# A change to a kernel

A Trainium2 kernel in raw Bass. Each change is traced through the code before it is run; then its result is given, and at the end why.

## The inputs

From the reference program:

~~~python
D_MODEL = 1024
BATCH = 1
SEQ = 1024
DEPTH = 1
DEC_BATCH = 8
DEC_SEQ = 1
PAST_LEN = 1024
PAGE_SIZE = 128
N_META = 16
D_RWKV = D_MODEL // 2
RWKV_HEAD = 64
H_RWKV = D_RWKV // RWKV_HEAD
LORA_DECAY = 64
LORA_A = 64
LORA_GATE = 128
D_FOX = D_MODEL // 2
FOX_HEAD = 64
H_FOX = D_FOX // FOX_HEAD
D_FF = 4 * D_MODEL
Q_BLOCK = 128
D_SHIFT = 3 * D_RWKV + LORA_DECAY + LORA_A + LORA_GATE
D_FOX_IN = 3 * D_FOX + H_FOX
D_GATES = 2 * D_MODEL
D_IN = D_SHIFT + D_FOX_IN + D_GATES
RMS_EPS = 1e-6
GN_EPS = 64e-5
kernel_name = 'rwkv7_fox_gated_hybrid_step'
~~~

The reference program's inputs, by name, type and shape:

~~~text
x_prompt: float32 [1, 1024, 1024]
x_sample: float32 [8, 1, 1024]
state_shift: float32 [1, 8, 1792]
state_wkv: float32 [1, 8, 8, 64, 64]
cache_k: float32 [1, 80, 128, 8, 64]
cache_v: float32 [1, 80, 128, 8, 64]
cache_logf: float32 [1, 80, 128, 8]
page_table: int32 [8, 8]
meta_tokens: float32 [16, 1024]
norm_mix: float32 [1, 1024]
w_in: float32 [1, 1024, 5384]
mu_shift: float32 [1, 1792]
w0: float32 [1, 512]
w_decay_up: float32 [1, 64, 512]
a0: float32 [1, 512]
w_a_up: float32 [1, 64, 512]
w_g_up: float32 [1, 128, 512]
k_k: float32 [1, 512]
k_a: float32 [1, 512]
r_k: float32 [1, 8, 64]
ln_x_w: float32 [1, 512]
ln_x_b: float32 [1, 512]
b_forget: float32 [1, 8]
w_br_rwkv: float32 [1, 512, 1024]
w_br_fox: float32 [1, 512, 1024]
w_out: float32 [1, 1024, 1024]
norm_ffn: float32 [1, 1024]
w_ffn_up: float32 [1, 1024, 4096]
w_ffn_down: float32 [1, 4096, 1024]
norm_final: float32 [1024]
~~~

## The kernel

This version passes the check below. Parts that the changes do not touch are left out, as marked.

~~~python
from contextlib import ExitStack
import numpy as np
import concourse.bass as bass
from concourse import mybir
from concourse.alu_op_type import AluOpType as ALU
F32 = mybir.dt.float32
F32R = mybir.dt.float32r
I32 = mybir.dt.int32
ACT = mybir.ActivationFunctionType
AX = mybir.AxisListType
P = 128
D = 1024
KT = D // P
T_META, SEQ, DEC = 16, 1024, 8
TP = T_META + SEQ
TS = TP + DEC
TT = 1050
NG, G = 3, TT // 3
C = 104
NC = TP // C
HD = 64
NH = 8
HP = NH // 2
# ... lines 24 to 29 left out
C_ID, C_ONE, C_BLK, C_SUF = 0, 128, 256, 384
# ... lines 31 to 33 left out
N_LV = 7
C_ALL = C_LV + N_LV * C
V_NM, V_NF, V_NL, V_MU, V_W0, V_A0, V_KK, V_KA, V_RK, V_LW, V_LB, V_EPS, V_GEPS, V_BF = (
    0, 8, 16, 24, 38, 42, 46, 50, 54, 58, 62, 66, 67, 68)
V_ALL = 70
# ... lines 39 to 47 left out
NS = 8
# ... lines 49 to 52 left out
        self.eng, self.sem, self.base, self.n = eng, sem, 0, 0
# ... lines 54 to 65 left out
        self.sem, self.names, self.next = sem, names, 0
    def after(self, c, name):
        return c * len(self.names) + (self.names.index(name) + 2)
    def before(self, c):
        return c * len(self.names) + 1
    def done(self, ins, name):
        assert self.names[self.next] == name, (self.names[self.next], name)
        self.next = (self.next + 1) % len(self.names)
        ins.then_inc(self.sem, 1)
def build(nc, A):
    with ExitStack() as ctx:
# ... lines 77 to 81 left out
        PS = ctx.enter_context(nc.psum_tensor("ps", [P, 8, 512], F32))
# ... lines 83 to 92 left out
        def keep_tensor(name, *dims):
# ... lines 94 to 96 left out
        cst = keep_tensor("constants", C_ALL)
# ... lines 98 to 104 left out
        par = keep_tensor("params", V_ALL)
# ... lines 106 to 126 left out
            def take(self, *dims):
                n = 1
                for d in dims:
                    n *= d
                v = view(self.at, *dims)
                self.at += n
                assert self.at <= self.end, (self.at, self.end)
                return v
        XT = view(ar, KT, TT)
# ... lines 136 to 140 left out
        ident = cst[:, C_ID:C_ID + P]
        ones = cst[:, C_ONE:C_ONE + P]
        blk = cst[:, C_BLK:C_BLK + P]
# ... lines 144 to 233 left out
        def act_rms(act, n):
            rstd = norms[n][2]
            for g in range(NG):
                act.wait_ge(ssum_ready[n], g + 1)
                act.activation(rstd[:, g * G:(g + 1) * G], norm_out(n, g), ACT.Ln, scale=1.0 / D,
                               bias=par[:, V_EPS:V_EPS + 1]).then_inc(rms_ready[n], 1)
            act.wait_ge(rms_ready[n], NG)
            act.activation(rstd, rstd, ACT.Exp, scale=-0.5).then_inc(rms_ready[n], 1)
        def dve_add_square(dve, n, k, slot):
# ... lines 243 to 246 left out
            dve.tensor_tensor(sqsum, sqsum, sq[:, slot], ALU.add).then_inc(sq_added, 1)
# ... lines 248 to 262 left out
            def run(self, n=None):
                for s, g, i, k in self.left[:n]:
                    m = NG * s + g
                    at = slice(g * G, (g + 1) * G)
                    if i == 0:
                        if g == 0 and self.ns:
                            self.pe.wait_ge(wf_done[s], self.v - V_FOX0)
                        elif g == 0:
                            self.pe.wait_ge(w_in[s], 16 * self.v + 16)
                        self.pe.wait_ge(sub_read, 2 * NG * self.v + (m + 1 - 2 * NG * V_FOX0))
                    if m == 0 and self.first is not None and k < NS:
                        self.pe.wait_ge(self.first, k + 1)
                    out, w = PS[:, 6 + m % 2, 0:G], W[:, s, k * P:(k + 1) * P]
                    if k < self.ns:
                        wl_ = WL[:, s, k * P:(k + 1) * P]
                        self.pe.matmul(out, fill_w(s, k), HF[k][:, at], start=(i == 0), stop=False)
                        self.pe.matmul(out, fill_w(s, k), HL[:, k, at], start=False, stop=False)
                        last = self.pe.matmul(out, wl_, HF[k][:, at], start=False, stop=(i == KT - 1))
                    else:
                        last = self.pe.matmul(out, w, HT[:, k, at], start=(i == 0), stop=(i == KT - 1))
                    if i == KT - 1:
                        last.then_inc(unit_done if g == NG - 1 else sub_done, 1)
                self.left = self.left[n:] if n is not None else []
        def act_fill(act, v, m, dst):
# ... lines 287 to 291 left out
            act.copy(dst, PS[:, 6 + m % 2, 0:G]).then_inc(sub_read, 1)
# ... lines 293 to 339 left out
        r_att.at = ar + 6 * HP * C
# ... lines 341 to 410 left out
        Lc, Lm = r_ch.take(HP, C), r_ch.take(HP, C)
        E1, E2, E3 = r_ch.take(HP, C), Lm, r_ch.take(HP, C)
        AR = r_ch.take(HP, 2, C)
        Kc, Bc, Vc = r_ch.take(HP, C), r_ch.take(HP, C), r_ch.take(HP, C)
        Kn, BGc, Bn, Vn = r_ch.take(512), r_ch.take(2 * HP, C), r_ch.take(512), r_ch.take(512)
        HB, HR = 64, C - 64
        Xm, XTr, XTF = r_ch.take(NH, HB), r_ch.take(NH, HB), r_ch.take(NH, C)
        r_c2 = r_ch
        MK = r_c2.take(NH, 2, C)
        MB = r_c2.take(NH, 2, C)
        T1 = r_c2.take(NH, HB)
        Bm = r_c2.take(NH, HB), r_c2.take(NH, HB)
        identP = r_c2.take(HB)
# ... lines 424 to 431 stand in the diff
        y_at = SB_COLS - HP * TT
        hf_b = own("fill_high_b", y_at, NS - NSA, TT, dtype=F32R)
        HF = [hf_a[:, k] if k < NSA else hf_b[:, k - NSA] for k in range(NS)]
        wfb_at = y_at + -(-(NS - NSA) * TT // 8) * 8
        YTc = view(wfb_at + (NS - 4) * P, HP, C)
# ... lines 437 to 450 left out
        def fill_split_high(act, i, s):
            act.wait_ge(w_in[s], 16 * i + 16 * (V_FOX0 + 1))
            for k0, k1, t in WF[s]:
                last = act.copy(t, W[:, s, k0 * P:k1 * P])
            last.then_inc(wf_high[s], 1)
        def fill_split_low(dve, i, s):
            dve.wait_ge(wf_high[s], i)
            for k0, k1, t in WF[s]:
# ... lines 459 to 482 stand in the diff
        ds_var = sem("ds_var")
        o_pe, o_done = sem("o_pe"), sem("o_done")
        r_ds = Region(ar, ar_end - ar)
        r_ds.take(6 * HP * C + 2 * TT)
        dS = r_ds.take(DEC // 2, NH, HD)
# ... lines 488 to 498 left out
        r_ds.at = r_f.at
# ... lines 500 to 509 left out
        def sflat(bank, n, c0=0):
# ... lines 511 to 513 left out
        def _(sp):
# ... lines 515 to 524 left out
            sp.dma_start(par, A["par"]).then_inc(par_in, 16)
# ... lines 526 to 568 left out
            def load_bg(c):
                sp.wait_ge(ch_pool.sem, ch_pool.before(c))
                here = slice(c * C, (c + 1) * C) if isinstance(c, int) else bass.ds(c * C, C)
                sp.dma_start(BGc, bg_dram[:, :, here]).then_inc(bg_in, 16)
            def keep_y(c):
                sp.wait_ge(ch_pool.sem, ch_pool.before(c))
                here = slice(c * C, (c + 1) * C) if isinstance(c, int) else bass.ds(c * C, C)
                sp.dma_start(y_dram[:, :, here], YTc).then_inc(y_stored, 16)
            def sp_chunk(c, gates, more, lf_of):
                if more:
                    sp.wait_ge(ch_dve.sem, ch_dve.after(c, "a"))
                    sp.wait_ge(ch_act.sem, ch_act.after(c, "v"))
# ... lines 581 to 609 left out
                sp_chunk(c, False, True, c)
            with sp.Fori(C_FOX, DEC) as c:
                sp_chunk(c, True, True, c)
            sp_chunk(NC - 2, True, True, None)
            sp_chunk(NC - 1, True, False, None)
# ... lines 615 to 620 stand in the diff
                sp.dma_start(samp_dram[:, :, p * P:(p + 1) * P].rearrange("k b c -> b k c"),
                             d_nat[p * DEC:(p + 1) * DEC]).then_inc(ds_store, 16)
            sp.wait_ge(ds_store, 16 * HP)
            def spread(dst, kind):
                for e in range(2):
                    sp.dma_start(dst[e * HD:(e + 1) * HD].rearrange("p b h k -> p (b h k)"),
                                 samp_dram[kind, e * (DEC // 2):(e + 1) * (DEC // 2), :]
                                 .rearrange("b n -> (b n)").partition_broadcast(HD)).then_inc(ds_load, 16)
            keep_y(NC)
            sp.wait_ge(sp_stored, 16)
            for dst, kind in ((dKK, 1), (dW, 0), (dB, 2), (dK, 3)):
                spread(dst, kind)
# ... lines 633 to 662 left out
            for r in range(HP):
# ... lines 664 to 667 left out
                if r == 0:
                    load_nc(1)
                    sp.wait_ge(y_stored, 16 * (NC + 1))
# ... lines 671 to 726 left out
        def _(pe):
# ... lines 728 to 788 left out
            for p in range(HP):
                if p:
                    pe.wait_ge(lora_read, 2 * p)
                for g in range(NG):
                    for m in range(2):
                        rows = slice(m * HD, (m + 1) * HD)
# ... lines 795 to 804 left out
            for p in range(HP):
# ... lines 806 to 808 left out
                for g in range(NG):
                    last = pe.matmul(PS[:, 3 * (p % 2) + g, 0:G], blk, prk[p][:, g * G:(g + 1) * G], start=True,
                                     stop=True)
                last.then_inc(krk_done, 1)
                if p < 2:
                    gate_low(10 + 2 * p + (p > 0), 13 + 2 * p)
# ... lines 815 to 825 stand in the diff
                    pe.wait_ge(steps.sem, steps.after(c, name))
                def natural(src, bank, name):
                    for p in range(HP):
                        last = pe.transpose(PS[0:C, bank, p * P:(p + 1) * P], src[:, p], ident)
                    ch_pe.done(last, name)
                def vcols(h):
                    at = h % HP * P + h // HP * HD
                    return slice(at, at + HD)
                def hrows(h):
                    return slice(h // HP * HD, (h // HP + 1) * HD)
                def by_halves(bank, j, lhs, rhs, h=None):
                    at = slice(j * HB, (j + 1) * HB)
                    a = lhs[:, (bank % 2) * 4 + j]
                    b = rhs if h is None else rhs[:, h]
                    pe.matmul(PS[top, bank, at], a[top], b[top], start=True, stop=True)
# ... lines 841 to 852 stand in the diff
                wait(ch_dve, "b")
                natural(Bc, 1, "nat_b")
                natural(Vc, 3, "nat_v")
                wait(ch_dve, "a")
                for i in range(2):
                    for m, src, bank in (("k", Kc, 4), ("b", Bc, 0)):
                        if i:
                            wait(ch_dve, f"mask_{m}0")
                        elif m == "b":
                            wait(ch_act, "nat_k")
                            wait(ch_dve, "nat_b")
                        for j in range(2):
                            for e in range(2):
                                rows, p = slice(e * HD, (e + 1) * HD), 2 * i + j
                                last = pe.matmul(PS[0:C, bank + e, j * 2 * C:(j + 1) * 2 * C], src[rows, p],
                                                 AR[rows, p].rearrange("p a b -> p (a b)"), start=True,
                                                 stop=True)
                        ch_pe.done(last, f"prod_{m}{i}")
                    fill.run(2)
# ... lines 872 to 882 stand in the diff
                for lv in LEVELS[:-1]:
                    for q in range(2):
                        if q == 0:
                            pe.wait_ge(ch_pool.sem, ch_pool.after(c, f"bm_{lv}_low"))
                        if lv > 1:
                            wait(ch_dve, f"x_{lv - 1}_{q}_x")
# ... lines 889 to 918 stand in the diff
                for q in range(2):
                    wait(ch_act, f"t1_{lv}_{q}")
# ... lines 921 to 964 stand in the diff
            for kind in range(5):
                pe.transpose(PS[0:HP * DEC, kind // 4, kind % 4 * P:(kind % 4 + 1) * P],
                             d_col[:, kind].rearrange("p a b -> p (a b)"), ident)
            for half in range(2):
                last = pe.matmul(PS[half * HD:(half + 1) * HD, 3, 0:HP * DEC], ident[:, (1 - half) * HD:(2 - half) * HD],
# ... lines 970 to 980 left out
            for v in range(V_GATE0 + (NC - C_FOX), V_BR0 - 1):
                gates = Filler(pe, v, NS)
                if v == V_BR0 - 2:
                    gates.run(NG * KT)
                    pe.wait_ge(ds_dve, 3)
                    pe.transpose(PS[0:BH, 2, 0:P], dU.rearrange("p b h -> p (b h)"), ident).then_inc(ds_pe, 1)
# ... lines 987 to 1014 left out
            def pe_bias():
# ... lines 1016 to 1026 left out
                for g in range(4):
                    for half in range(2):
                        for s in range(2):
                            rows = slot(lfp[:, 4 * half + g], s)
                            if g:
                                pe.matmul(quarter(half, s, 0, g), rows, ones4[:, 0:g], start=False, stop=False,
                                          skip_group_check=True)
                            pe.matmul(quarter(half, s, g, 1), rows, suf.unsqueeze(1), start=False, stop=(g == 3),
                                      skip_group_check=True)
                for half in range(2):
                    last = pe.matmul(PS[half * HD:(half + 1) * HD, 6, O_OWN:O_OWN + 2],
                                     qkd.rearrange("p b h -> p (b h)"), ones[:, 0:2], start=True, stop=True,
                                     skip_group_check=True)
                last.then_inc(da_ready, 1)
            def pe_swap(src, at):
                for half in range(2):
                    last = pe.matmul(PS[half * HD:(half + 1) * HD, 6, at:at + 2],
                                     ident[:, (1 - half) * HD:(2 - half) * HD], src, start=True, stop=True,
                                     skip_group_check=True)
                last.then_inc(da_ready, 1)
            def pe_weights():
# ... lines 1048 to 1050 left out
                pe.matmul(PS[:, 6, O_OT:O_OT + DEC * NH], ones, da_dg, start=True, stop=True,
                          skip_group_check=True).then_inc(da_ready, 1)
            def pe_values(r):
# ... lines 1054 to 1056 left out
                for g in range(4):
                    for s in range(2):
                        for half in range(2):
                            m, at = 32 * (2 * s + half), 32 * (2 * half + s)
                            last = pe.matmul(PS[m:m + 32, 7, :], da_pT[:, g, at:at + 32],
                                             Vp[s][:, 4 * half + g, 0:NH * HD], start=(g == 0), stop=(g == 3),
                                             skip_group_check=True)
# ... lines 1064 to 1140 left out
            pe.wait_ge(vt_read, NC)
# ... lines 1142 to 1225 left out
        def _(act):
# ... lines 1227 to 1230 left out
            for k in range(KT):
                act.wait_ge(x_in[k], 16)
                act.activation(H0[0][:, k], HT[:, k, :], ACT.Identity,
                               scale=par[:, V_NM + k:V_NM + k + 1]).then_inc(h0_hi, 1)
# ... lines 1235 to 1251 left out
            for p in range(HP):
                act.activation(YT[:, p, :], YT[:, p, :], ACT.Exp, scale=-0.5).then_inc(kinv_made, 1)
# ... lines 1254 to 1257 left out
            act.copy(g3(f_part), grp(0)).then_inc(f_kept, 1)
            act.wait_ge(mixed, RW_T)
            act.activation(RW[:, 13, :], RW[:, 13, :], ACT.Sigmoid).then_inc(pa, 1)
            def gate_kept(n0, n1):
                for n in range(n0, n1):
                    p, g = divmod(n, NG)
                    act.wait_ge(gt_done, n + 1)
                    if p < HP:
                        act.copy(GT[:, p, g * G:(g + 1) * G], PS[:, 6 + n % 2, 0:G]).then_inc(gt_read, 1)
                    else:
                        act.activation(lfT[0:NH, g * G:(g + 1) * G], PS[0:NH, 6 + n % 2, 0:G], ACT.Identity,
                                       bias=par[0:NH, V_BF:V_BF + 1]).then_inc(gt_read, 1)
            for p in range(HP):
                for m, dst, par0 in ((0, LW, V_W0), (1, BB, V_A0)):
                    act.wait_ge(lora_done, 2 * p + m + 1)
                    act.activation(g3(dst[:, p]), grp(m), ACT.Sigmoid,
                                   bias=par[:, par0 + p:par0 + p + 1]).then_inc(lora_read, 1)
# ... lines 1275 to 1292 left out
            act.sem_inc(ch_act.sem, 1)
# ... lines 1294 to 1298 left out
            def act_chunk(c, gates, early=True):
# ... lines 1300 to 1302 left out
                    else:
                        s, g = divmod(m, NG)
                        act_fill(act, c + V_FOX0, m, FX[:, bass.ds(2 * c + s, 1), g * G:(g + 1) * G]
                                 .rearrange("p o n -> p (o n)"))
                def wait(steps, name):
# ... lines 1308 to 1313 stand in the diff
                ch_act.done(act.activation(E1, Lc, ACT.Exp, scale=-E_HALF), "e1")
                ch_act.done(act.activation(E3, Lc, ACT.Exp, scale=E_HALF), "e3")
                wait(ch_dve, "lm")
                ch_act.done(act.activation(E2, Lm, ACT.Exp, scale=-E_HALF), "e2")
                out(0)
                out(1)
                wait(ch_pe, "nat_k")
                ch_act.done(act.copy(Kn[0:C], PS[0:C, 0, :]), "nat_k")
# ... lines 1322 to 1328 stand in the diff
                for lv in LEVELS:
                    for q in range(2):
# ... lines 1331 to 1338 stand in the diff
                        fill_split_high(act, c + 1, 0)
                    if not early:
                        if lv == 1:
                            act.wait_ge(bg_stored, 16 * 2 * HP)
                        for k in (lv - 1, lv + 1) if lv + 1 >= NSA else (lv - 1,):
                            act.copy(HF[k], HT[:, k, :]).then_inc(hf_made, 1)
                wait(ch_pe, "u")
# ... lines 1346 to 1363 stand in the diff
            with act.Fori(1, C_FOX) as c:
                act_chunk(c, False)
            with act.Fori(C_FOX, NC - 1) as c:
                act_chunk(c, True)
            act_chunk(NC - 1, True)
            act.wait_ge(ch_pe.sem, ch_pe.before(NC))
            act.wait_ge(ds_pe, 1)
            act.copy(d_nat[0:HP * DEC].rearrange("p k c -> p (k c)"),
                     PS[0:HP * DEC, 0:2, :].rearrange("p a b -> p (a b)")[:, 0:5 * P]).then_inc(ds_act, 1)
            act.wait_ge(sp_stored, 16)
            act.wait_ge(ch_pool.sem, ch_pool.before(NC))
# ... lines 1375 to 1377 left out
            act.activation(f_t[0:NH], f_t[0:NH], ACT.Ln,
                           bias=cst[0:NH, C_ONE:C_ONE + 1]).then_inc(f_read, 1)
# ... lines 1380 to 1399 left out
            rows = slice(0, DEC // 2 * NH)
            order(act.activation(dst4[rows, 2, 0:2], dst4[rows, 1, 0:2], ACT.Ln, scale=1.0 / HD,
                                 bias=par[rows, V_GEPS:V_GEPS + 1]))
            act.activation(dst4[rows, 3, 0:2], dst4[rows, 2, 0:2], ACT.Exp, scale=-0.5).then_inc(ds_act, 1)
            gate_pair(PV_GATE - 1, range(NG))
            act.wait_ge(ds_pe, 3)
            for p in range(HP):
                act.activation(YD[:, p, 0:DEC], PS[:, 3, p * DEC:(p + 1) * DEC], ACT.Identity,
                               scale=par[:, V_LW + p:V_LW + p + 1],
                               bias=par[:, V_LB + p:V_LB + p + 1]).then_inc(ds_act, 1)
            gate_pair(PV_GATE - 1, range(NG, 2 * NG), more=False)
            def v_out(ts):
                for t in ts:
                    act.wait_ge(vt_ready, t + 1)
                    act.copy(vnat[0:C, t, :], PS[0:C, 4 + t % 2, :]).then_inc(vt_read, 1)
            def exps(u):
                i = u // HN
                for x, (qt, s0) in enumerate(chains(u)):
                    for e in range(2):
                        last = tt_last[u, x, e]
                        act.wait_ge(tt_done, last[0])
                        part = Sm[u % 3][0:C, e, s0:s0 + qt + 1].rearrange("p b t -> p (b t)")
# ... lines 1422 to 1454 left out
            for k in range(HP):
                act.copy(YS[0][:, k], YT[:, k, :]).then_inc(yh_made, 1)
            act_split(act, V_BR0, 1, of=BRO)
            act.wait_ge(da_step, 11)
            for k in range(HP):
                act.copy(FOXS[0][:, k], FX[:, k, :]).then_inc(fh_made, 1)
# ... lines 1461 to 1470 left out
            for k in range(KT):
# ... lines 1472 to 1474 left out
                act.activation(HS[0][:, k], XT[:, k, :], ACT.Identity,
                               scale=par[:, V_NF + k:V_NF + k + 1]).then_inc(h_hi, 1)
# ... lines 1477 to 1502 left out
            sums, rstd = norms[2][0][:, 1], norms[2][2]
# ... lines 1504 to 1507 left out
            def end_log(g):
                act.wait_ge(ssum_ready[2], g + 1)
                act.activation(rstd[:, g * G:(g + 1) * G], norm_out(2, g), ACT.Ln, scale=1.0 / D,
                               bias=par[:, V_EPS:V_EPS + 1]).then_inc(rms_ready[2], 1)
            def end_exp(g, count):
                act.wait_ge(rms_ready[2], count)
                part = rstd[:, g * G:(g + 1) * G]
                act.activation(part, part, ACT.Exp, scale=-0.5).then_inc(rms_ready[2], 1)
# ... lines 1516 to 1525 left out
        def _(dve):
# ... lines 1527 to 1530 left out
            for k in range(KT):
                dve.wait_ge(x_in[k], 16)
                dve.wait_ge(h0_hi, k + 1)
                dve.scalar_tensor_tensor(H0[1][:, k], HT[:, k, :], par[:, V_NM + k:V_NM + k + 1],
                                         H0[0][:, k].bitcast(F32), ALU.mult, ALU.subtract).then_inc(h0_ready, 1)
# ... lines 1536 to 1547 left out
            def mix_pair(i, more, tiles=range(2)):
                for s in tiles:
# ... lines 1550 to 1562 left out
                    dve.scalar_tensor_tensor(cut(0, TT), mtmp, par[:, bass.ds(2 * i + (V_MU + s), 1)],
                                             cut(0, TT), ALU.mult, ALU.add).then_inc(mixed, 1)
# ... lines 1565 to 1615 left out
            dve.sem_inc(ch_dve.sem, 1)
            def dve_chunk(c, early=True):
                def wait(steps, name):
                    dve.wait_ge(steps.sem, steps.after(c, name))
                def done(ins, name):
                    ch_dve.done(ins, name)
                    dve.wait_ge(ch_dve.sem, ch_dve.after(c, name))
                dve.wait_ge(ch_pe.sem, ch_pe.before(c))
# ... lines 1624 to 1628 left out
                wait(ch_act, "e1")
                done(dve.tensor_tensor(AR[:, :, 1], CH[:, 0], E1, ALU.mult), "r")
                wait(ch_act, "e3")
                done(dve.tensor_tensor(Kc, CH[:, 1], E3, ALU.mult), "k")
                done(dve.tensor_tensor(Bc, CH[:, 5], E3, ALU.mult), "b")
                wait(ch_act, "e2")
                done(dve.tensor_tensor(AR[:, :, 0], CH[:, 4], E2, ALU.mult), "a")
                wait(ch_pe, "nat_b")
                done(dve.tensor_copy(Bn[0:C], PS[0:C, 1, :]), "nat_b")
                wait(ch_pe, "nat_v")
                done(dve.tensor_copy(Vn[0:C], PS[0:C, 3, :]), "nat_v")
                cm = cst[0:C, C_CM:C_CM + 2 * C].unsqueeze(1).unsqueeze(1).to_broadcast([C, 2, 2, 2 * C])
                for i in range(2):
                    for m, dst, bank in (("k", MK, 4), ("b", MB, 0)):
                        wait(ch_pe, f"prod_{m}{i}")
# ... lines 1644 to 1656 left out
                done(blocks_turned(Xm, XTr), "x_init")
                if early:
                    fill_split_low(dve, c, 1)
                def quad(ap, q):
                    return ap[0:C, 4 * q:4 * q + 4].rearrange("p a b -> p (a b)")
                for lv in LEVELS:
                    def moved(bank, part, n):
                        return PS[part, bank, 0:4 * HB].rearrange("p (a b) -> p a b", a=4)[:, :, 0:n]
                    if lv < N_LV - 1:
# ... lines 1666 to 1672 stand in the diff
                        if lv < N_LV - 2:
                            done(blocks_turned(XTr[:, four], Xm[:, four]), f"x_{lv}_{q}_xt")
# ... lines 1675 to 1711 stand in the diff
            for k in range(NS):
                dve.tensor_tensor(HL[:, k], HT[:, k, :], HF[k], ALU.subtract).then_inc(hl_made, 1)
            with dve.Fori(1, NC - 1) as c:
                dve_chunk(c)
            dve_chunk(NC - 1)
            dve.wait_ge(f_read, 2)
            order(dve.tensor_scalar(lfT[0:NH], lfT[0:NH], 0.0, None, ALU.min))
            order(dve.tensor_tensor(lfT[0:NH], lfT[0:NH], f_t[0:NH], ALU.subtract))
            order(dve.memset(f_ones[0:NH], 1.0))
            order(dve.tensor_tensor_scan(f_c[0:NH], f_ones[0:NH], lfT[0:NH, 0:TP], 0.0, ALU.mult, ALU.add))
# ... lines 1722 to 1744 left out
            dve.tensor_tensor(hmr, da_col[:, NH:NH + HP].unsqueeze(2).to_broadcast([P, HP, NH]),
                              da_col[:, 0:NH].unsqueeze(1).to_broadcast([P, HP, NH]), ALU.mult).then_inc(da_step, 1)
# ... lines 1747 to 1750 left out
            dve.wait_ge(ch_pool.sem, ch_pool.before(NC))
# ... lines 1752 to 1767 left out
            dve.tensor_tensor(dS, dS, dT, ALU.add).then_inc(ds_dve, 1)
# ... lines 1769 to 1771 left out
            dve.tensor_reduce(dU, dT, AX.X, ALU.add).then_inc(ds_dve, 1)
            dve.wait_ge(ds_pe, 2)
            rows = slice(0, DEC // 2 * NH)
            def spread(k):
                return dst4[rows, k, 0:2].unsqueeze(2).to_broadcast([DEC // 2 * NH, 2, HD])
# ... lines 1777 to 1785 left out
            dve.tensor_tensor(yn, yn, spread(3), ALU.mult).then_inc(ds_dve, 1)
# ... lines 1787 to 1813 left out
            def scaled(u):
# ... lines 1815 to 1818 left out
                for x, (qt, s0) in enumerate(chains(u)):
                    for e in range(2):
                        part = Sm[u % 3][0:C, e, s0:s0 + qt + 1].rearrange("p b t -> p (b t)")
# ... lines 1822 to 1836 left out
            def dve_decode(u):
                if K_END < u < K_END + 5:
                    dve.wait_ge(pv_done, u - 1)
                if u == K_END:
# ... lines 1841 to 1843 left out
                    dve.tensor_tensor(lft, lft, lfd, ALU.add).then_inc(da_step, 1)
# ... lines 1845 to 1899 left out
            def low_y(k):
                dve.wait_ge(yh_made, k + 1)
                dve.tensor_tensor(YS[1][:, k], YT[:, k, :], YS[0][:, k], ALU.subtract).then_inc(y_split, 1)
# ... lines 1903 to 2102 left out
    par = np.concatenate([cols(inp["norm_mix"][0]), cols(inp["norm_ffn"][0]), cols(inp["norm_final"]),
                          cols(inp["mu_shift"][0]), cols(inp["w0"][0]), cols(inp["a0"][0]), cols(inp["k_k"][0]),
                          cols(inp["k_a"][0]), cols(inp["r_k"][0]), cols(inp["ln_x_w"][0]),
                          cols(inp["ln_x_b"][0]), np.full((P, 1), 1e-6, f), np.full((P, 1), 64e-5, f), bfg,
                          np.zeros((P, 1), f)], 1)
# ... lines 2108 to 2122 left out
    sp = o["o_sp"].reshape(2, HD, HP, HD).transpose(2, 0, 3, 1).reshape(NH, HD, HD)
# ... lines 2124 to 2143 left out
~~~

## The check

Each version is built for the chip and then run in the instruction-level simulator with its race detector on. The run must end, and the outputs must be finite and agree with the reference within bounds. A version can fail by a data race, a semaphore race, a deadlock, NaN or inf, wrong values, a read of memory that it has not written, or a refusal by the build. The simulator fills memory that was never written with NaN and refuses most reads of bytes that still belong to an earlier tile.

## Change 1, to the kernel above

~~~diff
--- before.py
+++ after.py
@@ -424,8 +424,7 @@
         top, low = slice(0, HB), slice(HB, C)
         Zm = r_c2.take(512)
         NU = T1.rearrange("p a b -> p (a b)")
-        Yc = Xm.rearrange("p a b -> p (a b)")
-        gst = r_c2.take(4, NH)
+        ZT, YS_c, SQ_c, RS_c = Lm, E3, Lm, Lc
         St = r_ch.take(HP, HD)
         hf_at = -(-r_ch.at // 8) * 8
         hf_a = own("fill_high", hf_at, NSA, TT, dtype=F32R)
@@ -459,24 +458,25 @@
                 last = dve.tensor_tensor(WL[:, s, k0 * P:k1 * P], W[:, s, k0 * P:k1 * P], t, ALU.subtract)
             last.then_inc(wf_done[s], 1)
         bonus_added = sem("bonus_added")
-        LEVELS = range(1, N_LV)
+        LEVELS, ZN_LV = range(1, N_LV), N_LV - 3
         IN_LEVEL = (0, 0, 0, 8, 2)
         ch_pe = Steps(sem("ch_pe"), ["nat_k", "nat_b", "nat_v"]
                       + [f"prod_{m}{i}" for i in range(2) for m in "kb"] + ["z"]
-                      + [f"{t}_{lv}_{q}" for lv in LEVELS for t in ("t1", *(("t2x",) if lv < N_LV - 1 else ()),
-                                                                    *(("t2",) if lv >= N_LV - 2 else ()))
-                         for q in range(2)]
-                      + ["u", "y", "s", "yt"])
+                      + [x for lv in LEVELS for t in ("t1", *(("zn",) if lv == ZN_LV else ()),
+                                                      *(("t2x",) if lv < N_LV - 1 else ()),
+                                                      *(("t2",) if lv >= N_LV - 2 else ()))
+                         for x in ([t] if t == "zn" else [f"{t}_{lv}_{q}" for q in range(2)])]
+                      + ["u", "y", "s", "mean", "var"])
         ch_act = Steps(sem("ch_act"), ["v", "e1", "e3", "e2", "nat_k", "z"]
-                       + [f"t1_{lv}_{q}" for lv in LEVELS for q in range(2)]
-                       + ["nu", "ln", "rstd"] + [f"y_{p}" for p in range(HP)])
+                       + [x for lv in LEVELS for x in [f"t1_{lv}_{q}" for q in range(2)] + ["zn"] * (lv == ZN_LV)]
+                       + ["nu", "y", "ln", "rstd"] + [f"y_{p}" for p in range(HP)])
         ch_dve = Steps(sem("ch_dve"), [f"scan_{p}" for p in range(HP)] + ["lm", "r", "k", "b", "a", "nat_b", "nat_v"]
                        + [f"mask_{m}{i}" for i in range(2) for m in "kb"] + ["bm_0_top", "bm_0_low", "xt_init", "x_init"]
                        + [f"x_{lv}_{q}_{t}" for lv in LEVELS
                           for t, q in (([("x", 0), ("x", 1)] if lv < N_LV - 1 else [])
                                        + [(t, q) for q in range(2)
                                           for t in (("xt", "xl") if lv == N_LV - 2 else ("xt",))])]
-                       + ["sum", "mean", "state_sum", "state", "center", "sq", "var", "norm"])
+                       + ["center", "sq", "state_sum", "state", "norm"])
         ch_pool = Steps(sem("ch_pool"), [f"bm_{lv}_{b}" for lv in LEVELS[:-1] for b in ("top", "low")] + ["bonus", "gate"])
         ds_pe, ds_act, ds_dve = sem("ds_pe"), sem("ds_act"), sem("ds_dve")
         ds_store, ds_load = sem("ds_store"), sem("ds_load")
@@ -615,6 +615,7 @@
             sp.wait_ge(ch_pe.sem, ch_pe.before(NC))
             sp.wait_ge(ch_dve.sem, ch_dve.before(NC))
             sp.dma_start(A["o_sp"], St).then_inc(sp_stored, 16)
+            sp.wait_ge(ch_act.sem, ch_act.before(NC))
             sp.dma_start(dS.rearrange("p b h k -> p (b h k)"), A["st"]).then_inc(ds_load, 16)
             sp.wait_ge(ds_act, 1)
             for p in range(HP):
@@ -815,11 +816,6 @@
                 else:
                     fill0.run(4)
             pe.sem_inc(ch_pe.sem, 1)
-            def y_back(c):
-                pe.wait_ge(ch_dve.sem, ch_dve.after(c, "norm"))
-                for p in range(HP):
-                    last = pe.transpose(PS[:, 0, p * C:(p + 1) * C], Yc[0:C, p * P:(p + 1) * P], ident[0:C, 0:C])
-                ch_pe.done(last, "yt")
             def pe_chunk(c):
                 fill = Filler(pe, c + V_FOX0, NS, hl_made if c == 1 else None) if c else fill0
                 def wait(steps, name):
@@ -841,12 +837,10 @@
                     return pe.matmul(PS[low, bank, at], a[low, 0:HR], b[low], start=True, stop=True)
                 def by_rows():
                     return [(h, h // HP, h % HP, hrows(h)) for p in range(HP) for h in (p, p + HP)]
-                def z_out(e, p):
-                    return PS[0:C, 2 + e, p * HD:(p + 1) * HD]
-                if c:
-                    fill.run(4)
-                    y_back(c - 1)
-                fill.run(12 if c else 8)
+                def zy_out(rows, p, x=slice(0, 2)):
+                    at = p % 2 * 2 * C
+                    return PS[rows, 2 + p // 2, at + x.start * C:at + x.stop * C]
+                fill.run(16 if c else 8)
                 wait(ch_dve, "k")
                 pe.wait_ge(ch_act.sem, ch_act.before(c))
                 natural(Kc, 0, "nat_k")
@@ -872,11 +866,11 @@
                 wait(ch_dve, "mask_k1")
                 wait(ch_dve, "nat_v")
                 for h, e, p, rows in by_rows():
-                    pe.matmul(z_out(e, p), MK[0:C, h, 0], Vn[0:C, vcols(h)], start=(p == 0), stop=False,
-                              skip_group_check=True)
+                    pe.matmul(zy_out(rows, p), Vn[0:C, vcols(h)], MK[0:C, h].rearrange("p x t -> p (x t)"),
+                              start=(p % 2 == 0), stop=False, skip_group_check=True)
                 for h, e, p, rows in by_rows():
-                    last = pe.matmul(z_out(e, p), AR[rows, p, 0], St[rows, p], start=False, stop=(p == HP - 1),
-                                     skip_group_check=True)
+                    last = pe.matmul(zy_out(rows, p), St[rows, p], AR[rows, p].rearrange("p a b -> p (a b)"),
+                                     start=False, stop=(p % 2 == 1), skip_group_check=True)
                 ch_pe.done(last, "z")
                 fill.run(4)
                 wait(ch_dve, "x_init")
@@ -889,30 +883,36 @@
                         for j in range(4):
                             last = by_halves(q, j, Bm[lv % 2], Xm, 4 * q + j)
                         ch_pe.done(last, f"t1_{lv}_{q}")
+                    if lv == ZN_LV:
+                        wait(ch_act, "z")
+                        wait(ch_dve, f"x_{lv - 1}_0_x")
+                        for p in range(HP):
+                            last = pe.transpose(PS[0:C, 4, p * P:(p + 1) * P], ZT[:, p], ident)
+                        ch_pe.done(last, "zn")
                     if IN_LEVEL[lv - 1]:
                         fill.run(IN_LEVEL[lv - 1])
                     for q in range(2):
-                        wait(ch_act, f"t1_{lv}_{q}")
+                        wait(ch_act, "zn" if lv == ZN_LV else f"t1_{lv}_{q}")
                         if lv > 1:
                             wait(ch_dve, f"x_{lv - 1}_{q}_xt")
                         for j in range(4):
                             h = 4 * q + j
                             if lv < N_LV - 2:
-                                last = by_halves(2 + q, j, XTr, T1, h)
+                                last = by_halves(4 + q, j, XTr, T1, h)
                             else:
-                                last = pe.matmul(PS[top, 2 + q, j * HB:(j + 1) * HB], XTr[top, h], T1[top, h],
+                                last = pe.matmul(PS[top, 4 + q, j * HB:(j + 1) * HB], XTr[top, h], T1[top, h],
                                                  start=True, stop=True)
                         ch_pe.done(last, f"t2x_{lv}_{q}")
                 for q in range(2):
                     for j in range(4):
-                        last = by_halves(4 + q, j, T1, XTr, 4 * q + j)
+                        last = by_halves(q, j, T1, XTr, 4 * q + j)
                     ch_pe.done(last, f"t2_{N_LV - 2}_{q}")
                 lv = N_LV - 1
                 for q in range(2):
                     wait(ch_dve, f"x_{lv - 1}_{q}_x")
                     for j in range(4):
                         h = 4 * q + j
-                        last = pe.matmul(PS[low, q, j * HB:(j + 1) * HB], MB[top, h, 0, low], Xm[top, h],
+                        last = pe.matmul(PS[low, 4 + q, j * HB:(j + 1) * HB], MB[top, h, 0, low], Xm[top, h],
                                          start=True, stop=True)
                     ch_pe.done(last, f"t1_{lv}_{q}")
                 fill.run(2)
@@ -921,44 +921,40 @@
                     wait(ch_dve, f"x_{lv - 1}_{q}_xl")
                     for j in range(4):
                         h = 4 * q + j
-                        last = pe.matmul(PS[top, 4 + q, j * HB:j * HB + HR], T1[low, h], XTF[low, h, low],
+                        last = pe.matmul(PS[top, q, j * HB:j * HB + HR], T1[low, h], XTF[low, h, low],
                                          start=True, stop=True)
                     ch_pe.done(last, f"t2_{lv}_{q}")
                 def u_out(e, p):
                     return PS[0:C, 4 + e, p * HD:(p + 1) * HD]
-                def y_out(e, p):
-                    return PS[0:C, 2 + e, p * HD:(p + 1) * HD]
                 def s_out(rows, p):
                     return PS[rows, 1, p * HD:(p + 1) * HD]
-                fill.run(2)
-                wait(ch_act, "z")
+                wait(ch_act, "zn")
                 wait(ch_dve, f"x_{N_LV - 1}_1_xt")
                 for h, e, p, rows in by_rows():
-                    last = pe.matmul(u_out(e, p), XTF[0:C, h], Zm[0:C, h * HD:(h + 1) * HD], start=(p == 0),
+                    last = pe.matmul(u_out(e, p), XTF[0:C, h], Zm[0:C, vcols(h)], start=(p == 0),
                                      stop=(p == HP - 1), skip_group_check=True)
                 ch_pe.done(last, "u")
-                for h, e, p, rows in by_rows():
-                    pe.matmul(y_out(e, p), AR[rows, p, 1], St[rows, p], start=(p == 0), stop=False,
-                              skip_group_check=True)
-                for h, e, p, rows in by_rows():
-                    pe.matmul(y_out(e, p), MK[0:C, h, 1], Vn[0:C, vcols(h)], start=False, stop=False,
-                              skip_group_check=True)
-                fill.run(2)
-                wait(ch_act, "nu")
-                for h, e, p, rows in by_rows():
-                    last = pe.matmul(y_out(e, p), MB[0:C, h, 1], NU[0:C, h * HD:(h + 1) * HD], start=False,
-                                     stop=(p == HP - 1), skip_group_check=True)
-                ch_pe.done(last, "y")
+                fill.run(4)
                 for h, e, p, rows in by_rows():
                     pe.matmul(s_out(rows, p), Kn[0:C, vcols(h)], Vn[0:C, vcols(h)], start=(p == 0), stop=False,
                               skip_group_check=True)
+                wait(ch_act, "nu")
+                for h, e, p, rows in by_rows():
+                    last = pe.matmul(zy_out(rows, p, slice(1, 2)), NU[0:C, h * HD:(h + 1) * HD], MB[0:C, h, 1],
+                                     start=False, stop=True, skip_group_check=True)
+                ch_pe.done(last, "y")
                 for h, e, p, rows in by_rows():
                     last = pe.matmul(s_out(rows, p), Bn[0:C, vcols(h)], NU[0:C, h * HD:(h + 1) * HD], start=False,
                                      stop=(p == HP - 1), skip_group_check=True)
                 ch_pe.done(last, "s")
+                wait(ch_act, "y")
+                ch_pe.done(pe.matmul(PS[:, 0, 0:HP * C], blk, YS_c.rearrange("p a b -> p (a b)"), start=True,
+                                     stop=True), "mean")
+                fill.run(4)
+                wait(ch_dve, "sq")
+                ch_pe.done(pe.matmul(PS[:, 0, 0:HP * C], blk, SQ_c.rearrange("p a b -> p (a b)"), start=True,
+                                     stop=True), "var")
                 fill.run()
-                if c == NC - 1:
-                    y_back(c)
             for c in range(NC):
                 pe_chunk(c)
             pe.wait_ge(ch_act.sem, ch_act.before(NC))
@@ -1308,6 +1304,7 @@
                     act.wait_ge(steps.sem, steps.after(c, name))
                 act.wait_ge(ch_pe.sem, ch_pe.before(c))
                 act.wait_ge(ch_dve.sem, ch_dve.before(c))
+                act.wait_ge(ch_act.sem, ch_act.before(c))
                 act.wait_ge(st_in, 16 * c + 16)
                 ch_act.done(act.copy(Vc, CH[:, 2]), "v")
                 wait(ch_dve, "scan_3")
@@ -1322,7 +1319,9 @@
                 if early:
                     fill_split_high(act, c, 1)
                 wait(ch_pe, "z")
-                ch_act.done(act.copy(Zm[0:C].rearrange("p (e n) -> p e n", e=2), PS[0:C, 2:4, 0:HP * HD]), "z")
+                def zy_part(x):
+                    return PS[:, 2:4, 0:4 * C].rearrange("p b (a x t) -> p b a x t", a=2, x=2)[:, :, :, x]
+                ch_act.done(act.copy(ZT.rearrange("p (b a) t -> p b a t", b=2), zy_part(0)), "z")
                 def quad(ap, q):
                     return ap[0:C, 4 * q:4 * q + 4].rearrange("p a b -> p (a b)")
                 out(2)
@@ -1331,8 +1330,11 @@
                         wait(ch_pe, f"t1_{lv}_{q}")
                         if lv > 1:
                             wait(ch_pe, f"{'t2x' if lv < N_LV - 1 else 't2'}_{lv - 1}_{q}")
-                        part = slice(0, C) if lv < N_LV - 1 else low
-                        ch_act.done(act.copy(quad(T1, q)[part], PS[part, q, 0:4 * HB]), f"t1_{lv}_{q}")
+                        part, bank = (slice(0, C), q) if lv < N_LV - 1 else (low, 4 + q)
+                        ch_act.done(act.copy(quad(T1, q)[part], PS[part, bank, 0:4 * HB]), f"t1_{lv}_{q}")
+                    if lv == ZN_LV:
+                        wait(ch_pe, "zn")
+                        ch_act.done(act.copy(Zm[0:C], PS[0:C, 4, :]), "zn")
                     if lv == 4:
                         out(3)
                     if lv == 5:
@@ -1346,18 +1348,20 @@
                 ch_act.done(act.mul(NU[0:C].rearrange("p (e n) -> p e n", e=2), PS[0:C, 4:6, 0:HP * HD],
                                     -1.0), "nu")
                 out(4)
-                wait(ch_dve, "var")
-                ch_act.done(act.activation(gst[0:C, 2], gst[0:C, 1], ACT.Ln, scale=1.0 / HD,
-                                           bias=par[0:C, V_GEPS:V_GEPS + 1]), "ln")
+                wait(ch_pe, "y")
+                ch_act.done(act.copy(YS_c.rearrange("p (b a) t -> p b a t", b=2), zy_part(1)), "y")
+                wait(ch_pe, "var")
+                ch_act.done(act.activation(RS_c.rearrange("p a b -> p (a b)"), PS[:, 0, 0:HP * C], ACT.Ln,
+                                           scale=1.0 / HD, bias=par[:, V_GEPS:V_GEPS + 1]), "ln")
                 wait(ch_act, "ln")
-                ch_act.done(act.activation(gst[0:C, 3], gst[0:C, 2], ACT.Exp, scale=-0.5), "rstd")
+                ch_act.done(act.activation(RS_c, RS_c, ACT.Exp, scale=-0.5), "rstd")
                 out(5)
                 act.wait_ge(bg_in, 16 * c + 16)
                 if not isinstance(c, int) or c > 0:
                     act.wait_ge(y_stored, 16 * c)
-                wait(ch_pe, "yt")
+                wait(ch_dve, "norm")
                 for p in range(HP):
-                    ch_act.done(act.activation(YTc[:, p], PS[:, 0, p * C:(p + 1) * C], ACT.Identity,
+                    ch_act.done(act.activation(YTc[:, p], YS_c[:, p], ACT.Identity,
                                                scale=par[:, V_LW + p:V_LW + p + 1],
                                                bias=par[:, V_LB + p:V_LB + p + 1]), f"y_{p}")
             act_chunk(0, False, early=False)
@@ -1666,7 +1670,7 @@
                         part = slice(0, C) if lv < N_LV - 2 else top
                         for q in range(2):
                             wait(ch_pe, f"t2x_{lv}_{q}")
-                            done(dve.tensor_tensor(quad(Xm, q)[part], quad(Xm, q)[part], PS[part, 2 + q, 0:4 * HB],
+                            done(dve.tensor_tensor(quad(Xm, q)[part], quad(Xm, q)[part], PS[part, 4 + q, 0:4 * HB],
                                                    ALU.subtract), f"x_{lv}_{q}_x")
                     for q in range(2):
                         four = slice(4 * q, 4 * q + 4)
@@ -1675,37 +1679,24 @@
                             continue
                         wait(ch_pe, f"t2_{lv}_{q}")
                         if lv < N_LV - 1:
-                            done(dve.tensor_tensor(XTF[top, four, top], XTr[top, four], moved(4 + q, top, HB),
+                            done(dve.tensor_tensor(XTF[top, four, top], XTr[top, four], moved(q, top, HB),
                                                    ALU.subtract), f"x_{lv}_{q}_xt")
-                            done(dve.tensor_tensor(XTF[low, four, low], XTr[low, four, 0:HR], moved(4 + q, low, HR),
+                            done(dve.tensor_tensor(XTF[low, four, low], XTr[low, four, 0:HR], moved(q, low, HR),
                                                    ALU.subtract), f"x_{lv}_{q}_xl")
                         else:
-                            done(dve.tensor_scalar(XTF[top, four, low], moved(4 + q, top, HR), -1.0, None, ALU.mult),
+                            done(dve.tensor_scalar(XTF[top, four, low], moved(q, top, HR), -1.0, None, ALU.mult),
                                  f"x_{lv}_{q}_xt")
                 fill_split_low(dve, c + 1, 0)
-                def heads(ap):
-                    return ap.rearrange("p (h v) -> p h v", h=NH)
-                def spread(ap):
-                    return ap.unsqueeze(2).to_broadcast([C, NH, HD])
-                def by_head(ap):
-                    return ap.rearrange("p (e a v) -> p e a v", e=2, a=HP)
-                def spread4(k):
-                    return gst[0:C, k].rearrange("p (e a) -> p e a", e=2).unsqueeze(3).to_broadcast([C, 2, HP, HD])
-                y = PS[0:C, 2:4, 0:HP * HD].rearrange("p e (a v) -> p e a v", a=HP)
-                ych = Yc[0:C].rearrange("p (a e v) -> p e a v", a=HP, e=2)
-                wait(ch_pe, "y")
-                done(dve.tensor_reduce(gst[0:C, 0].rearrange("p (e a) -> p e a", e=2), y, AX.X, ALU.add), "sum")
-                done(dve.tensor_scalar(gst[0:C, 0], gst[0:C, 0], 1.0 / HD, None, ALU.mult), "mean")
+                wait(ch_pe, "mean")
+                done(dve.scalar_tensor_tensor(YS_c, PS[:, 0, 0:HP * C].rearrange("p (a b) -> p a b", a=HP), -1.0 / HD,
+                                              YS_c, ALU.mult, ALU.add), "center")
+                done(dve.tensor_tensor(SQ_c, YS_c, YS_c, ALU.mult), "sq")
                 wait(ch_pe, "s")
                 done(dve.tensor_tensor(St, St, PS[:, 1, 0:HP * HD].rearrange("p (a b) -> p a b", a=HP),
                                        ALU.add), "state_sum")
                 done(dve.tensor_tensor(St, St, E1[:, :, C - 1:C].to_broadcast([P, HP, HD]), ALU.mult), "state")
-                done(dve.tensor_tensor(ych, y, spread4(0), ALU.subtract), "center")
-                done(dve.tensor_tensor(by_head(Zm[0:C]), ych, ych, ALU.mult), "sq")
-                done(dve.tensor_reduce(gst[0:C, 1].rearrange("p (e a) -> p e a", e=2), by_head(Zm[0:C]), AX.X,
-                                       ALU.add), "var")
                 wait(ch_act, "rstd")
-                done(dve.tensor_tensor(ych, ych, spread4(3), ALU.mult), "norm")
+                done(dve.tensor_tensor(YS_c, YS_c, RS_c, ALU.mult), "norm")
             dve_chunk(0, early=False)
             dve.wait_ge(hf_made, NS)
             dve.wait_ge(unit_done, 2 * V_FOX0 + 2)
~~~

### Trace

1. Inventory, in diff order.
- Names: `Yc` and `gst` go. `ZT` and `SQ_c` alias `Lm` (already `E2`), `YS_c` aliases `E3`, `RS_c` aliases `Lc`.
- Step lists: PE gains "zn", "mean", "var" and loses "yt". ACT gains "zn" and "y". DVE's tail becomes center, sq, state_sum, state, norm.
- SP: one wait on `ch_act.before(NC)` before the `dS` load.
- PE: `y_back` goes; z and y are produced transposed in banks 2 and 3; t2x moves to 4+q, t2 to q, the last t1 to 4+q; "zn" uses bank 4; mean and var use bank 0; fills are moved.
- ACT: self-wait at chunk start; z, the bank of the last t1 copy, zn, y, ln, rstd and y_p are rewritten.
- DVE: bank numbers move and the normalisation is rewritten.

2. Do the step lists match the issue order? `N_LV = 7` gives levels 1 to 6 and `ZN_LV = 4`. PE issues t1_4_0, t1_4_1, zn, t2x_4_0, t2x_4_1, and later t1_5, t2x_5, t2_5, t1_6, t2_6, u, y, s, mean, var. The list gives exactly that. ACT: t1_4_0, t1_4_1, zn, ..., nu, y, ln, rstd, y_0 to y_3; equal. DVE's tail is equal. The assertion in `done` holds.

3. Transposed z, in numbers. `Vn[0:C, vcols(h)]` is [104, 64] and `MK[0:C, h]` flattened is [104, 208], so the output is 64 rows by 208 columns. For p = 0, 1, 2, 3 it lies in bank 2, 2, 3, 3 at column 0, 208, 0, 208, ending at 416 of 512. `start` holds for p = 0 and p = 2. Could a start clear another head's partial? For p = 0, h = 0 clears bank 2 in quadrants 0 and 1, and h = 4 clears quadrants 2 and 3. Then p = 1 finds clear bits and overwrites. The Trainium skill's PSUM page confines a clear to the bank and the written quadrants, so nothing is lost. The `St` matmuls then add: contraction over k, output [v, t], the transpose of the old product.

4. Does the y half survive until the NU product? Between "z" and "y", PE writes banks 0 and 1 (t1, t2), 4 and 5 (t2x, zn, last t1, u), 1 (s), and 6 and 7 (fills). None is 2 or 3. The closing matmul has `start=False` on `slice(1, 2)`, whose bits are set, and adds MB1 times NU. The sum keeps the old three terms.

5. Head layout. `zy_part(x)` gives [128, b, a, t], and `ZT` splits p as 2b+a, agreeing with `p // 2` and `p % 2`. Transposing `ZT[:, p]` puts head (e, p) at column p·128+e·64, which is `vcols(h)`; the u matmul reads `Zm[0:C, vcols(h)]`. NU keeps `h * HD`. The operands have at most three free dims.

6. Bank reuse in the levels. t2x_1 in 4 and 5 follows prod_k there; PE waited for mask_k1. At level 4, zn overwrites bank 4 after `x_3_0_x`, its last reader; bank 5's reader was waited for by t1_4_1. t2x_4 then waits for ACT "zn", which in the cumulative count also covers t1_4_0 and t1_4_1, so T1 is ready.
t2_5 writes bank q after ACT read t1_5_q, waited for in the t2x loop. The last t1 writes 4+q after `x_5_q_x`. t2_6 writes q after `x_5_q_xl`, DVE's last read there. u takes 4 and 5 after both t1_6 reads, which t2_6 waited on. `by_halves` selects heads by `bank % 2`, still q for 4+q.

7. Tail banks. `s` starts bank 1 after `x_6_1_xt`, the last reader. mean enters bank 0 under the same earlier wait; var replaces it after "sq", hence after center's read. ACT's ln reads var; the next `natural(Kc, 0, ...)` waits `ch_act.before(c)`. Bank 1 is retaken by nat_b after DVE "b" of the next chunk, beyond state_sum. No collision found.

8. Does ZT overwrite a live E2? DVE "a" is E2's printed reader, and PE's z waits for nat_v, later in the DVE count. ACT writes ZT only after PE z. `SQ_c` in the same bytes follows mean, hence zn's read. The next "lm" follows DVE's wait on `ch_pe.before(c)`, which covers var. This alias closes.

9. YS_c and RS_c. E3 feeds DVE "k" and "b", done well before ACT "y". Center waits for mean, which read YS_c; sq, norm and y_p chain by waits. The next e3 overwrites YS_c, with `act.wait_ge(ch_act.sem, ch_act.before(c))` ahead. RS_c goes into Lc long after e1, e3 and lm read it; the in-place Exp waits "ln", norm waits "rstd". The next scan on DVE follows norm, which `done` waits for. Pool's lines are left out, so whether Pool touches these buffers is not shown.

10. Can the moved fills starve ACT? A group is 8 fills and `out(4)` needs 40. For c ≥ 1: 16 at the start, 4 in the prod loops (20), 4 after z (24), 8 in level 4 (32), 2 in level 5 (34), 2 (36), 4 after u (40). All 40 precede `wait(ch_act, "nu")`. `out(3)` needs 32, reached before t2x_4. After mean 44, after var 48, so `out(5)` is fed. ACT reaches "y" from nu and out(4); PE gives y after nu; DVE's sq needs mean. Each wait points backward. At the next chunk, 16 fills need out(4) and out(5), which precede ACT's norm wait. For c = 0 the fills before the nu wait total the same as before.

11. Values. `blk` sums 64 rows if it is the block of ones its name suggests; its definition is left out, though the key normalisation uses it too. Center adds -1/64 of the sum; Ln uses 1/64 plus the epsilon, filled on all 128 partitions. Scale and bias columns suit the partition e·64+v, and YTc keeps its layout. Center has one PSUM input and one SBUF input, which is legal for VectorE.

12. End of chunks. ACT still reads YS_c after DVE finishes, while `dS` may take those bytes. SP now waits `ch_act.before(NC)`. ACT's last trip needs `y_stored` at 16·(NC-1) and no printed later store: only `keep_y(NC)` follows, and it is beyond that number. PE's surviving `pe.wait_ge(ch_act.sem, ch_act.before(NC))` leads to ds_pe, then ACT's later writes and f_read for DVE. The order is closed on the printed lines.

13. Weighing. Space shrinks by gst's 32 columns. The riskiest new access is YS_c over E3 across the chunk boundary and into `dS`, closed by the ACT self-wait and SP's new wait. The remaining risk is in unprinted Pool lines and in the PSUM group left open across z and y. The forecast is that the version passes.

Verdict before the run: it passes the check (chance of passing: 80 in 100).

### Result

The version passed the check.

## Why change 1 passed

A near version failed with a data race:

~~~text
PsumBankConflict: PSUM bank conflict (core 0): Activation READ(ps) and the earlier PE WRITE(ps) both use PSUM bank 0, partitions 0-31, and nothing orders them: the earlier instruction is PE instruction #1184 and engine Activation is only synchronized with PE instructions through #1174.
Prior Instruction I-3785 :  PE Matmult out=[dt.float32@ps_set+384:[[4096, 104], [1, 128]]] in=[dt.float32@constants_49_set:[[1552, 128], [1, 128]], dt.float32@arena_58_set+5116:[[30088, 128], [1, 104]]] start_tensor_calc=True stop_tensor_calc=True is_transpose=True tile_size=(128, 128) tile_position=(0, 0) 
[cut]
~~~

From that version to this one (the hunks that bear on the fault; 3 others are left out):

~~~diff
--- before.py
+++ after.py
@@ -883,14 +884,14 @@
                             last = by_halves(q, j, Bm[lv % 2], Xm, 4 * q + j)
                         ch_pe.done(last, f"t1_{lv}_{q}")
-                    if lv == 1:
+                    if lv == ZN_LV:
                         wait(ch_act, "z")
+                        wait(ch_dve, f"x_{lv - 1}_0_x")
                         for p in range(HP):
-                            last = pe.transpose(PS[0:C, p // 2, 4 * HB + p % 2 * P:4 * HB + (p % 2 + 1) * P],
-                                                ZT[:, p], ident)
+                            last = pe.transpose(PS[0:C, 4, p * P:(p + 1) * P], ZT[:, p], ident)
                         ch_pe.done(last, "zn")
                     if IN_LEVEL[lv - 1]:
                         fill.run(IN_LEVEL[lv - 1])
                     for q in range(2):
-                        wait(ch_act, f"t1_{lv}_{q}")
+                        wait(ch_act, "zn" if lv == ZN_LV else f"t1_{lv}_{q}")
                         if lv > 1:
                             wait(ch_dve, f"x_{lv - 1}_{q}_xt")
@@ -1331,7 +1333,7 @@
                         part, bank = (slice(0, C), q) if lv < N_LV - 1 else (low, 4 + q)
                         ch_act.done(act.copy(quad(T1, q)[part], PS[part, bank, 0:4 * HB]), f"t1_{lv}_{q}")
-                    if lv == 1:
+                    if lv == ZN_LV:
                         wait(ch_pe, "zn")
-                        ch_act.done(act.copy(Zm[0:C].rearrange("p (b n) -> p b n", b=2), PS[0:C, 0:2, 4 * HB:]), "zn")
+                        ch_act.done(act.copy(Zm[0:C], PS[0:C, 4, :]), "zn")
                     if lv == 4:
                         out(3)
~~~

The riskiest place is the bank that receives the "zn" transposes. In the near version they went at level 1 into `PS[0:C, p // 2, 4 * HB + p % 2 * P:...]`, beside the t1 products. For p = 1 that is bank 0, offset 256 + 128 = 384, the message's `ps_set+384`. The only wait there was `wait(ch_act, "z")`, which does not cover the later copy of t1_1_0 out of bank 0.

The count fits. t1_1_1 is four heads of two matmuls, 1175 to 1182, so p = 1 is #1184. ACT was synchronised only through #1174, likely the end of t1_1_0. The columns differ; the bank and quadrant do not. The Trainium skill's PSUM page states the same rule: order engines by bank × quadrant, not by address.

This version writes `PS[0:C, 4, p * P:(p + 1) * P]` at `lv == ZN_LV`, level 4. ACT's t1 copies then read banks 0 and 1. Bank 4's last reader is DVE's `x_3_0_x`, awaited by `wait(ch_dve, f"x_{lv - 1}_0_x")` and already by t1_4_0. ACT reads bank 4 only after PE "zn", and PE refills it with t2x_4_0 only after `wait(ch_act, "zn" if lv == ZN_LV else ...)`.

On a chip. No chip run of this version is shown, and a pass in the simulator leaves that open.

The trace in hindsight. The forecast was right. Step 6 decided it: zn takes bank 4 after `x_3_0_x`, and t2x_4 waits for ACT "zn". It did not remark that t1 copies may still run during zn, in banks 0 and 1. Step 13 called YS_c the riskiest access; the one failure shown was in zn's bank. Step 10's recount holds: 16, 20, 24, 32, 34, 36, 40, and 32 before nu for c = 0 in both versions. In the simulator the pass settles step 13's doubts about the unprinted Pool lines and the group left open across z and y. Step 9's Pool access, step 11's meaning of `blk` and step 12's "may take those bytes" rested on left-out lines.

To carry over. When a change moves a PE result into another PSUM bank, list every other engine's reads and writes of that bank and quadrant, at any columns, and find the wait that orders each of them against the write.
